# A change to a kernel

A Trainium2 kernel in Tile for eight cores. Each change is traced through the code before it is run; then its result is given, and at the end why.

## The inputs

From the reference program:

~~~python
D_MODEL = 1024
BATCH = 1
SEQ = 1024
DEPTH = 2
N_AB_LAYERS = (DEPTH + 1) // 2
N_C_LAYERS = DEPTH // 2
RG_WIDTH = D_MODEL
RG_BLOCKS = 8
RG_BLOCK_DIM = RG_WIDTH // RG_BLOCKS
RG_CONV = 4
RG_C = 8.0
HG_WIDTH = D_MODEL
HG_HEAD_DIM = 128
HG_HEADS = HG_WIDTH // HG_HEAD_DIM
HG_CHUNK = 64
AB_IN_WIDTH = 2 * RG_WIDTH + 4 * HG_WIDTH
AB_MIX_WIDTH = RG_WIDTH + HG_WIDTH
AB_SPLITS = [RG_WIDTH, 2 * RG_WIDTH, 2 * RG_WIDTH + HG_WIDTH,
             2 * RG_WIDTH + 2 * HG_WIDTH, 2 * RG_WIDTH + 3 * HG_WIDTH]
RW_WIDTH = 2 * D_MODEL
RW_HEAD_DIM = 64
RW_HEADS = RW_WIDTH // RW_HEAD_DIM
RW_LORA = 64
RMS_EPS = 1e-6
GN_EPS = 64e-5
kernel_name = "hybrid_rglru_hgrn2_rwkv7_trunk"
_first_inputs = setup_float32
_narrow_inputs = setup_float32
~~~

The reference program's inputs, by name, type and shape, before any split over the cores:

~~~text
x: bfloat16 [1, 1024, 1024]
ab_norm_g: bfloat16 [1, 1024]
ab_w_in: bfloat16 [1, 1024, 6144]
rg_conv_w: bfloat16 [1, 4, 1024]
rg_conv_b: bfloat16 [1, 1024]
rg_w_a: bfloat16 [1, 8, 128, 128]
rg_b_a: bfloat16 [1, 1024]
rg_w_x: bfloat16 [1, 8, 128, 128]
rg_b_x: bfloat16 [1, 1024]
rg_lambda: bfloat16 [1, 1024]
hg_lb_logits: bfloat16 [2, 1024]
hg_norm_g: bfloat16 [1, 128]
ab_w_out: bfloat16 [1, 2048, 1024]
c_norm_g: bfloat16 [1, 1024]
c_mu: bfloat16 [1, 6, 1024]
c_w_r: bfloat16 [1, 1024, 2048]
c_w_k: bfloat16 [1, 1024, 2048]
c_w_v: bfloat16 [1, 1024, 2048]
c_w_g: bfloat16 [1, 1024, 2048]
c_w0: bfloat16 [1, 2048]
c_w1: bfloat16 [1, 1024, 64]
c_w2: bfloat16 [1, 64, 2048]
c_a0: bfloat16 [1, 2048]
c_a1: bfloat16 [1, 1024, 64]
c_a2: bfloat16 [1, 64, 2048]
c_k_k: bfloat16 [1, 2048]
c_k_a: bfloat16 [1, 2048]
c_r_k: bfloat16 [1, 32, 64]
c_lnx_g: bfloat16 [1, 2048]
c_lnx_b: bfloat16 [1, 2048]
c_w_o: bfloat16 [1, 2048, 1024]
final_g: bfloat16 [1024]
~~~

## The kernel

This version passes the check below. Parts that the changes do not touch are left out, as marked.

~~~python
import math
from contextlib import ExitStack
from concourse import bass, mybir
from concourse import masks as cmasks
BF = mybir.dt.bfloat16
F32 = mybir.dt.float32
AF = mybir.ActivationFunctionType
OP = mybir.AluOpType
G8 = [list(range(8))]
AX = ("core_a", "core_b", "hbm")
W = 130
NEG = -math.exp(-0.5)
def input_shard_spec():
    return {
        "rg_conv_w": (None, None, AX),
        "rg_conv_b": (None, AX),
        "rg_w_a": (None, AX, None, None),
        "rg_b_a": (None, AX),
        "rg_w_x": (None, AX, None, None),
        "rg_b_x": (None, AX),
        "rg_lambda": (None, AX),
        "hg_lb_logits": (None, AX),
# ... lines 23 to 36 left out
PA = [
# ... lines 38 to 45 left out
PB = [
# ... lines 47 to 56 left out
def flat_rows(ap, n):
    nd = len(ap.shape)
    f = ap[tuple(slice(None) for _ in range(nd))].flatten()
    return f.rearrange("(r f) -> r f", r=n)
def kernel(tc, ins, outs):
    nc = tc.nc
    V, S, P, T = nc.vector, nc.scalar, nc.gpsimd, nc.tensor
    pid = nc.partition_id()
    E = mybir.EngineType
    CORE3 = {E.Activation, E.DVE, E.PE, E.Pool}
    def mm(out, lhsT, rhs, start=True, stop=True):
        T.matmul(out, lhsT, rhs, start=start, stop=stop, skip_group_check=True)
    def act(out, in_, func, bias=None, scale=1.0, accum_out=None):
        kw = {}
        if bias is not None:
            kw["bias"] = bias
        if accum_out is not None:
            kw["accum_out"] = accum_out
        S.activation(out, in_, func, scale=scale, **kw)
    def ln_exp():
        S.preload_act_table_set("natural_log_exp_and_others")
    def exp_tanh():
        S.preload_act_table_set("exp_and_others")
    def warm(ps, src, n):
        for _ in range(n):
            mm(ps, ident[:], src)
    def flat(x):
        return x.rearrange("p a b -> p (a b)")
    def blk(x):
        return x.rearrange("p (c t) -> p c t", c=8)
    def blk4(x):
        return x.rearrange("p (c t) -> p c t", c=4)
    def a2a(out, in_, pattern, after=None):
        with tc.collective(replica_groups=G8, shared_outs=[out], sems=1) as cc:
            (recv,) = cc.sems
            inc = cc.remote_dma_broadcast_einops(out, in_, remote_sem=recv, **pattern)
            if after is not None:
                after()
            cc.wait_inc(recv, inc, acquire=[out])
    AG = dict(repeat="R p a f -> S p a R f")
    H = [slice(0, 512), slice(512, 1024)]
    HB = [slice(0, 4), slice(4, 8)]
    st_all = ExitStack()
    with st_all:
# ... lines 101 to 107 left out
        ident = cp.tile([128, 128], BF, name="ident")
        prowA = cp.tile([128, 128], BF, name="prowA")
        prowB = cp.tile([128, 128], BF, name="prowB")
        eps = cp.tile([128, 6], F32, name="eps")
        wrk = [wp.tile([128, 8, 256], BF, name=f"wrk{i}") for i in range(3)]
        wrk.append(wg_.tile([128, 8, 256], BF, name="wrk3"))
        lora1 = wp.tile([128, 8, 128], BF, name="lora1")
        lora2 = wp.tile([128, 256], BF, name="lora2")
        wab = wp.tile([128, 2, 128], BF, name="wab")
        wout = wop.tile([128, 16, 1024], BF, name="wout")
        xown = hp.tile([128, 1024], BF, name="xown")
        xh = hp.tile([8, 1024], BF, name="xh")
        esel = hp.tile([8, W], BF, name="esel")
        ish = hp.tile([128, W], BF, name="ish")
        yg = hp.tile([128, 2, 8, W], BF, name="yg")
        DM = hp.tile([128, 48, 128], BF, name="DM")
        hT = rp.tile([128, 8, W], BF, name="hT")
        lT = rp.tile([128, 8, 128], BF, name="lT")
        xig = rp.tile([128, 8, 128], BF, name="xig")
        GG = [rp.tile([128, 8], F32, name=f"GG{p}") for p in range(2)]
        hc = rp.tile([128, 16], F32, name="hc")
        m2 = cp.tile([128, 256], BF, name="m2")
        mL = cp.tile([128, 128], BF, name="mL")
        ones = cp.tile([128, 128], BF, name="ones")
        obd = cp.tile([128, 128], BF, name="obd")
        obdh = cp.tile([128, 128], BF, name="obdh")
        cbd = cp.tile([128, 128], BF, name="cbd")
        bdm = cp.tile([128, 2, 128], BF, name="bdm")
        esrc = cp.tile([8, 9], BF, name="esrc")
        PC = {}
# ... lines 138 to 142 left out
        pcols = [cp.tile([128, npar[s_]], F32, name=f"pcol{s_}") for s_ in range(2)]
        def col(name, i=0, n=1):
            s_, o = PC[name]
            return pcols[s_][:, o + i : o + i + n]
        def diag(out, cols, n):
            P.affine_select(
                out=out,
                in_=cols.unsqueeze(2).broadcast_to([128, n, 128]),
                compare_op=OP.is_equal,
                fill=0.0,
                base=0,
                pattern=[[0, n], [-1, 128]],
                channel_multiplier=1,
            )
        lwstk, hpstk = ExitStack(), ExitStack()
        hph = hpstk.enter_context(tc.psum_pool(name="hph", bufs=1))
        with lwstk:
            lw = lwstk.enter_context(tc.sbuf_pool(name="l1w", bufs=1))
            win = [lw.tile([128, 8, 128], BF, name=f"win{j}") for j in range(6)]
            xnT = lw.tile([128, 8, 8, 128], BF, name="xnT")
            def ldw(j):
                nc.sync.dma_start(
                    out=win[j][:],
                    in_=ins["ab_w_in"][0, :, bass.ds(pid * 128 + j * 1024, 128)].rearrange("(k p) f -> p k f", p=128),
                )
# ... lines 168 to 171 left out
            ):
                gbc = xp.tile([128, 1024], BF, name="gbc")
                xn = xp.tile([128, 1024], BF, name="xn")
                xo = xp.tile([128, 8, 128], BF, name="xo")
                nc.sync.dma_start(out=xown[:], in_=ins["x"][0, bass.ds(pid * 128, 128), :])
                nc.sync.dma_start(out=gbc[:], in_=ins["ab_norm_g"][0:1, :].broadcast_to([128, 1024]))
                cmasks.make_identity(nc, ident[:])
                P.memset(prowA[:], 0.0)
                for i, v in enumerate((1e-6, 64e-5, 1.0, 1e-18, -math.log(2.0), 0.0)):
# ... lines 181 to 187 left out
                nc.sync.dma_start(out=wab[:, 0, :], in_=ins["rg_w_a"][0, 0])
                nc.sync.dma_start(out=wab[:, 1, :], in_=ins["rg_w_x"][0, 0])
                P.memset(prowB[:], 0.0)
                P.memset(esrc[:], 0.0)
                P.tensor_copy(esrc[:, 1:9], ident[0:8, 0:8])
                cmasks.make_upper_triangular(nc, m2[:, 0:128], val=1.0, diag=False)
                cmasks.make_upper_triangular(nc, m2[:, 128:256], val=1.0, diag=True)
                P.memset(ones[:], 1.0)
                P.memset(ish[:], 0.0)
                P.tensor_copy(ish[:, 2:W], ident[:])
                P.memset(esel[:], 0.0)
                ss = xp.tile([128, 1], F32, name="ss")
                rs = xp.tile([128, 1], F32, name="rs")
                junk = xp.tile([128, 1024], BF, name="junk")
# ... lines 202 to 204 left out
                tps = [xps.tile([128, 4, 128], BF, name="xps") for _ in range(2)]
# ... lines 206 to 211 left out
                wps = xps.tile([128, 512], F32, name="wps")
                warm(wps[:], gbc[:, 0:512], 12)
                S.copy(xo[:, 0:4], tps[0][:])
                V.tensor_copy(xo[:, 4:8], tps[1][:])
                def later():
                    P.memset(win[1][0:1, 0, 0:1], 0.0)
# ... lines 218 to 220 left out
                for name, n in PB:
                    o = PC[name][1]
                    nc.sync.dma_start(out=prowB[o : o + n, :], in_=flat_rows(ins[name], n))
                nc.sync.dma_start(out=xh[:], in_=ins["x"][0].rearrange("(a b) f -> a b f", b=128)[:, 127, :])
                nc.sync.dma_start(out=esel[:, 1:2], in_=esrc[:, bass.ds(pid, 1)])
# ... lines 226 to 244 left out
            hps = [hph.tile([128, 3, W], F32, name=f"hps{i}") for i in range(3)]
            def hview(d):
                return hps[d // 3][:, d % 3, :]
            def hmix(c):
                for d in range(8):
                    for R_ in range(8):
                        mm(hview(d), wout[:, c * 8 + R_, d * 128 : d * 128 + 128], yg[:, c, R_, :], start=False, stop=(R_ == 7 and c == 1))
# ... lines 252 to 255 left out
            ):
                def pt(shape=None, dt=F32):
                    return pp.tile(shape or [128, 512], dt, name="pp")
# ... lines 259 to 261 left out
                dg = lp.tile([128, 4, 128], BF, name="dg")
                diag(dg[:], col("rg_conv_w", 0, 4), 4)
                sc = lp.tile([128, 16], F32, name="sc")
# ... lines 265 to 281 left out
                def proj(j, n):
                    ps = pt()
                    for k in range(8):
                        mm(ps[:], win[j][:, k, :], flat(xnT[:, k])[:, H[n]], start=(k == 0), stop=(k == 7))
                    return ps
                thf = lp.tile([128, 1024], F32, name="thf")
                for n in range(2):
                    ps = proj(3, n)
                    act(thf[:, H[n]], ps[:], AF.Tanh, scale=0.5)
                lf = lp.tile([128, 1024], F32, name="lf")
                ln_exp()
                act(lf[:], thf[:], AF.Ln, scale=sc[:, 8:9], bias=sc[:, 10:11])
                xa = lp.tile([128, 1028], BF, name="xa")
                P.memset(xa[:, 0:4], 0.0)
                ys = lp.tile([128, 2, 8, W], BF, name="ys")
                P.memset(ys[:, :, :, 0:2], 0.0)
                st = lp.tile([128, 8, 128], BF, name="st")
                P.memset(st[:, 0, :], 0.0)
                kf = lp.tile([128, 1024], F32, name="kf")
                cum = lp.tile([128, 1024], F32, name="cum")
# ... lines 302 to 314 left out
                sga = lp.tile([128, 1024], BF, name="sga")
                sgb = lp.tile([128, 1024], BF, name="sgb")
                def silu(dst, n, ps):
                    sg = lp.tile([128, 512], F32, name="sg", tag="sgrr", bufs=2)
                    act(sg[:], ps[:], AF.Tanh, scale=0.5)
                    V.scalar_tensor_tensor(dst[:, H[n]], sg[:], 1.0, ps[:], OP.add, OP.mult)
                xc = lp.tile([128, 1024], BF, name="xc")
# ... lines 322 to 326 left out
                cumn = lp.tile([128, 8, 128], F32, name="cumn")
                cb = blk(cum[:])
                V.tensor_tensor(cumn[:], cb, cb[:, :, 63:64].broadcast_to([128, 8, 128]), OP.subtract)
                gg = lp.tile([128, 8], F32, name="gg")
# ... lines 331 to 333 left out
                thr = lp.tile([128, 1024], F32, name="thr")
                thi = lp.tile([128, 1024], BF, name="thi")
# ... lines 336 to 342 left out
                ep = lp.tile([128, 8, 128], F32, name="ep")
                en = lp.tile([128, 8, 128], F32, name="en")
                tl = lp.tile([128, 1024], F32, name="tl")
                a = lp.tile([128, 1024], F32, name="a", tag="cum")
                asq = lp.tile([128, 1024], F32, name="asq", tag="lf")
                gx = lp.tile([128, 1024], F32, name="gx", tag="thf")
# ... lines 349 to 353 left out
                ki = lp.tile([128, 8, 128], BF, name="ki")
                ke = lp.tile([128, 7, 128], BF, name="ke")
# ... lines 356 to 358 left out
                qd = lp.tile([128, 8, 128], BF, name="qd")
# ... lines 360 to 367 left out
                vn = lp.tile([128, 8, 128], BF, name="vn")
# ... lines 369 to 375 left out
                ken = lp.tile([128, 7, 128], BF, name="ken")
# ... lines 377 to 381 left out
                sT = lp.tile([128, 8, 128], BF, name="sT")
# ... lines 383 to 389 left out
                hsf = lp.tile([128, 1024], F32, name="hsf", tag="lf")
# ... lines 391 to 415 left out
                rrs = []
                for c4 in range(2):
                    o2 = lp.tile([128, 512], BF, name="o2", bufs=2)
# ... lines 419 to 421 left out
                    rr = lp.tile([128, 512], F32, name="rr", tag="sgrr", bufs=2)
# ... lines 423 to 431 left out
                for d in range(8):
                    ds_ = slice(d * 128, d * 128 + 128)
                    mm(hview(d), xown[:, ds_], ish[:], start=(d % 3 == 0), stop=False)
                    mm(hview(d), xh[:, ds_], esel[:], start=False, stop=False)
                wps = pt()
                warm(wps[:], xnT[:, 0, 0:4, :].rearrange("p a b -> p (a b)"), 8)
                hmix(0)
                warm(wps[:], xnT[:, 0, 0:4, :].rearrange("p a b -> p (a b)"), 6)
        h2stk = ExitStack()
        hq = h2stk.enter_context(tc.sbuf_pool(name="hq", bufs=1, side="right"))
        lo = hq.tile([128, 128], BF, name="lo")
        xi = {i: hq.tile([128, 8, 128], BF, name=f"xi{i}") for i in (2, 1, 4, 0, 3)}
        xi[5] = xig
        vstk, tstk = ExitStack(), ExitStack()
        XV = {}
        with tc.psum_pool(name="ph", bufs=1) as ph, tc.manual_schedule(engines=CORE3):
# ... lines 448 to 455 left out
            sps = ph.tile([128, 256], F32, name="sps")
            h2 = hq.tile([128, 8, W], BF, name="h2")
# ... lines 458 to 461 left out
            for d in range(8):
                mm(sps[:, 0:W], ones[:], h2[:, d, :], start=(d == 0), stop=(d == 7))
            rst = hq.tile([128, W], F32, name="rst")
            rsb = hq.tile([128, W], F32, name="rsb")
            act(rst[:], sps[:, 0:W], AF.Ln, scale=1.0 / 1024, bias=eps[:, 0:1])
            act(rsb[:], rst[:], AF.Exp, scale=-0.5)
            u = hq.tile([128, 8, W], BF, name="u")
            dl = hq.tile([128, 8, 128], BF, name="dl")
# ... lines 470 to 473 left out
            def lerp(i):
                for n in range(2):
                    ps = ph.tile([128, 4, 128], F32, name="lerp", bufs=3)
                    for d4 in range(4):
                        d = 4 * n + d4
                        mm(ps[:, d4, :], ident[:], u[:, d, 2:130], start=(d4 == 0), stop=False)
                        mm(ps[:, d4, :], DM[:, i * 8 + d, :], dl[:, d, :], start=False, stop=True)
                    (S.copy if n == 0 else V.tensor_copy)(xi[i][:, HB[n]], ps[:])
# ... lines 482 to 487 left out
            XV[2] = vpb.tile([128, 8, 8, 128], BF, name="xv2")
# ... lines 489 to 499 left out
            for i in (0, 3, 5):
                lerp(i)
                if i != 5:
                    XV[i] = (vp if i == 3 else vpb).tile([128, 8, 8, 128], BF, name=f"xv{i}")
# ... lines 504 to 511 left out
        XV[5] = vgp.tile([128, 8, 8, 128], BF, name="xv5")
        a2a(XV[5][:], xi[5][:], AG)
        el = st_all.enter_context(tc.sbuf_pool(name="el", bufs=1, side="right", reuse_waits="tile"))
        AR = [el.tile([128, 8, 2, 128], BF, name=f"AR{p}") for p in range(2)]
        NB = [el.tile([128, 8, 128], BF, name=f"NB{p}") for p in range(2)]
        KI = [el.tile([128, 8, 128], BF, name=f"KI{p}") for p in range(2)]
        gate = el.tile([128, 2, 1024], BF, name="gate")
        bonv = el.tile([128, 2, 1024], BF, name="bonv")
        rk = el.tile([128, 2, 1024], BF, name="rk")
        VP = el.tile([128, 8, 2, 3, 64], BF, name="VP")
        V.memset(VP[:, :, :, 1, :], 0.0)
        pstk = ExitStack()
        pp = pstk.enter_context(tc.psum_pool(name="pp2", bufs=8))
        pstk.enter_context(tc.manual_schedule(engines=CORE3))
        def proj2(ps, wi, p, xv, n):
            for k in range(8):
                mm(ps[:], wrk[wi][:, k, p * 128 : p * 128 + 128], flat(xv[:, k])[:, H[n]], start=(k == 0), stop=(k == 7))
        def pt2():
            return pp.tile([128, 512], F32, name="pp2")
        kr = [tp.tile([128, 1024], BF, name=f"kr{p}") for p in range(2)]
        ri = [tp.tile([128, 1024], BF, name=f"ri{p}") for p in range(2)]
        tha = [tp.tile([128, 1024], BF, name=f"tha{p}") for p in range(2)]
        Wp = [tp.tile([128, 8, 129], BF, name=f"Wp{p}") for p in range(2)]
        Wn = [tp.tile([128, 8, 128], BF, name=f"Wn{p}") for p in range(2)]
        sss = {}
        order = [(n, p) for n in range(2) for p in range(2)]
        pend = None
        def ssq(item):
            (n_, p_), ksq_ = item
            ps2 = pt2()
            mm(ps2[:], obd[:], ksq_[:])
            sss[(n_, p_)] = ps2
        def kproj(n, p):
            ps = pt2()
            proj2(ps, 0, p, XV[2], n)
            V.tensor_copy(kr[p][:, H[n]], ps[:])
            ksq = tpb.tile([128, 512], BF, name="ksq", bufs=4)
            act(ksq[:], ps[:], AF.Square, scale=col("c_k_k", p))
            return ((n, p), ksq)
        def rinv(n, p):
            rl = tpb.tile([128, 512], F32, name="rl", bufs=2)
            act(rl[:], sss[(n, p)][:], AF.Ln)
            act(ri[p][:, H[n]], rl[:], AF.Exp, scale=-0.5)
        lTf = flat(lT[:])
        k00 = kproj(0, 0)
        k01 = kproj(0, 1)
        th = []
        for p in range(2):
            t_ = tpb.tile([128, 1024], F32, name="th", tag="thcn", bufs=2)
            for n in range(2):
                ps = pt2()
                mm(ps[:], lora2[0:64, p * 128 : p * 128 + 128], lTf[0:64, H[n]])
                act(t_[:, H[n]], ps[:], AF.Tanh, bias=hc[:, p : p + 1], scale=0.5)
            th.append(t_)
        for p in range(2):
            for n in range(2):
                ps = pt2()
                mm(ps[:], lora2[64:128, p * 128 : p * 128 + 128], lTf[64:128, H[n]])
                act(tha[p][:, H[n]], ps[:], AF.Tanh, bias=hc[:, 2 + p : 3 + p], scale=0.5)
        k10 = kproj(1, 0)
        k11 = kproj(1, 1)
        for k_ in (k00, k01):
            ssq(k_)
        ln_exp()
        wsc = []
        for p in range(2):
            cum = tpb.tile([128, 1025], F32, name="cum")
            V.memset(cum[:, 0:1], 0.0)
            V.tensor_tensor_scan(cum[:, 1:1025], ones[:, 0:1].broadcast_to([128, 1024]), th[p][:], 0.0, OP.add, OP.add)
            cb = blk(cum[:, 0:1024])
            mid = cb[:, :, 64:65]
            cn = tpb.tile([128, 8, 129], F32, name="cn", tag="thcn", bufs=2)
            V.tensor_tensor(cn[:, :, 0:128], cb, mid.broadcast_to([128, 8, 128]), OP.subtract)
            V.tensor_tensor(cn[:, :, 128:129], blk(cum[:, 1:1025])[:, :, 127:128], mid, OP.subtract)
            V.tensor_tensor(GG[p][:, 0:7].unsqueeze(2), cb[:, 1:8, 64:65], cb[:, 0:7, 64:65], OP.subtract)
            act(Wp[p][:], cn[:], AF.Exp, scale=0.5 * NEG)
            act(Wn[p][:], cn[:, :, 1:129], AF.Exp, scale=-0.5 * NEG)
            if p == 0:
                rinv(0, 0)
                rinv(0, 1)
            act(GG[p][:, 0:7], GG[p][:, 0:7], AF.Exp, scale=0.5 * NEG)
        def kpart(n, p):
            hn = H[n]
            d_ = {}
            def f1():
                kk = tp.tile([128, 512], BF, name="kk", bufs=2)
                V.tensor_scalar(kk[:], kr[p][:, hn], col("c_k_k", p), None, OP.mult)
                V.scalar_tensor_tensor(kk[:], ri[p][:, hn], 1e12, kk[:], OP.min, OP.mult)
                d_["kk"] = kk
            def f2():
                kk = d_["kk"]
                nb = tp.tile([128, 512], BF, name="nb", bufs=2)
                V.tensor_scalar(nb[:], tha[p][:, hn], -0.5, -0.5, OP.mult, OP.add)
                V.tensor_tensor(nb[:], nb[:], kk[:], OP.mult)
                V.tensor_tensor(NB[p][:, HB[n]], blk4(nb[:]), Wn[p][:, HB[n]], OP.mult)
                V.tensor_tensor(AR[p][:, HB[n], 0, :], blk4(kk[:]), Wp[p][:, HB[n], 0:128], OP.mult)
            def f3():
                kaf = tp.tile([128, 512], BF, name="kaf", bufs=2)
                V.tensor_scalar(kaf[:], tha[p][:, hn], hc[:, 4 + p : 5 + p], hc[:, 6 + p : 7 + p], OP.mult, OP.add)
                V.tensor_tensor(kaf[:], kr[p][:, hn], kaf[:], OP.mult)
                V.tensor_tensor(KI[p][:, HB[n]], blk4(kaf[:]), Wn[p][:, HB[n]], OP.mult)
                V.tensor_tensor(rk[:, p, hn], rk[:, p, hn], kaf[:], OP.mult)
            return [f1, f2, f3]
        def rpart(n, p):
            ps = pt2()
            proj2(ps, 1, p, XV[0], n)
            V.tensor_tensor(AR[p][:, HB[n], 1, :], blk4(ps[:]), Wp[p][:, HB[n], 1:129], OP.mult)
            act(rk[:, p, H[n]], ps[:], AF.Copy, scale=col("c_r_k", p))
        def vpart(ps, c):
            for j in range(2):
                for k in range(8):
                    mm(ps[:, j, :], XV[3][:, k, c + j, :], wrk[2][:, k, :], start=(j == 0 and k == 0), stop=(k == 7))
            for j in range(2):
                S.copy(VP[:, c + j, :, 0:3:2, :], ps[:, j, :].rearrange("p (a h v) -> p a h v", a=2, h=2))
        for n in range(2):
            for p in range(2):
                rpart(n, p)
                if n == 0:
                    for f in kpart(0, p):
                        f()
            if n == 0:
                for k_ in (k10, k11):
                    ssq(k_)
                rinv(1, 0)
                rinv(1, 1)
        for c in (0, 2):
            vpart(pp.tile([128, 2, 256], F32, name="pp2"), c)
# ... lines 639 to 641 left out
        oT = wo2.tile([128, 2, 8, 128], BF, name="oT")
        yT = wo2.tile([128, 2, 1024], BF, name="yT")
        NPQ = 4
        PQ = [[wo2.tile([128, 2, 2, 128], BF, name=f"PQ{i}{h}") for h in range(2)] for i in range(NPQ)]
# ... lines 646 to 648 left out
        St = wo2.tile([128, 2, 2, 128], BF, name="St")
        P.memset(St[:, 0], 0.0)
        late = {}
        def load_late():
# ... lines 653 to 655 left out
            wo = wo3.tile([128, 16, 1024], BF, name="wo")
# ... lines 657 to 661 left out
            fgb = wo3.tile([128, 1024], BF, name="fgb")
            nc.sync.dma_start(out=fgb[:], in_=ins["final_g"][:].unsqueeze(0).broadcast_to([128, 1024]))
            og = wo3.tile([128, 2, 8, 128], BF, name="og")
# ... lines 665 to 670 left out
        ):
            B = [dict() for _ in range(8)]
# ... lines 673 to 675 left out
            def pick(n):
                ca, cd = 50 + n * 0.84, 65 + n * 1.04
                if load[0] + ca <= load[1] + cd:
                    load[0] += ca
                    return 0
                load[1] += cd
                return 1
            def ev(out, in_, n):
                (S.copy if pick(n) == 0 else V.tensor_copy)(out, in_)
            def dve(n):
                load[1] += 65 + n * 1.04
            def hs(h):
                return slice(h * 64, h * 64 + 64)
            def vwin(c, p, h):
                return VP[:, c, p, h : h + 2, :].rearrange("p a b -> p (a b)")
            def pre(c):
                b = B[c]
                def s12(h, which):
                    def f():
                        key = "M1" if which == 0 else "M2"
                        if key not in b:
                            b[key] = ck.tile([128, 2, 2, 256], BF, name=key, bufs=5)
                        src = NB if which == 0 else KI
                        s = psp.tile([128, 2, 256], F32, name="ps")
                        for p in range(2):
                            mm(s[:, p, :], src[p][hs(h), c, :], AR[p][hs(h), c].rearrange("p a b -> p (a b)"), start=(p == 0))
                        dst = b[key][:, :, h]
                        if pick(512) == 0:
                            S.copy(dst, s[:])
                            P.affine_select(
                                out=dst.rearrange("p a (q t) -> p a q t", q=2),
                                in_=dst.rearrange("p a (q t) -> p a q t", q=2),
                                compare_op=OP.is_ge,
                                fill=0.0,
                                base=-1,
                                pattern=[[0, 2], [1, 2], [1, 128]],
                                channel_multiplier=-1,
                            )
                        else:
                            V.tensor_tensor(dst, s[:], m2b, OP.mult)
                    return f
                def s3(h):
                    def f():
                        if "X" not in b:
                            b["X"] = ck.tile([128, 2, 2, 128], BF, name="X", bufs=5)
                        s = psp.tile([128, 2, 128], F32, name="ps")
                        for p in range(2):
                            mm(s[:, p, :], AR[p][hs(h), c, 0, :], NB[p][hs(h), c, :], start=(p == 0))
                        V.tensor_tensor(b["X"][:, :, h], s[:], mLb, OP.mult)
                        dve(256)
                    return f
                def bkf():
                    b["dg"] = ck.tile([128, 2, 128], BF, name="dg", bufs=5)
                    for p in range(2):
                        P.tensor_scalar(b["dg"][:, p, :], ident[:], GG[p][:, c : c + 1], None, OP.mult)
                    b["BK"] = ck.tile([128, 2, 2, 128], BF, name="BK", bufs=5)
                    s = psp.tile([128, 2, 2, 128], F32, name="ps")
                    for p in range(2):
                        mm(s[:, p, 0, :], NB[p][:, c, :], b["dg"][:, p, :], start=(p == 0))
                        mm(s[:, p, 1, :], KI[p][:, c, :], b["dg"][:, p, :], start=False)
                    ev(b["BK"][:], s[:], 512)
                return [s12(0, 0), s3(0), s12(1, 0), s3(1), s12(0, 1), s12(1, 1)], ([bkf] if c < 7 else [])
            def r0(c):
                b = B[c]
                R = prp.tile([128, 2, 2, 128], F32, name="R")
# ... lines 741 to 747 left out
                Rs = ck.tile([128, 2, 2, 128], BF, name="Rs", bufs=5)
                ev(Rs[:], R[:], 512)
                b["Rs"] = Rs
            def level_a(c, lev):
# ... lines 752 to 754 left out
                if lev < 6:
                    nT = psp.tile([128, 2, 2, 128], F32, name="ps")
# ... lines 757 to 759 left out
                    XTn = ck.tile([128, 2, 2, 128], BF, name="XT", bufs=7)
                    ev(XTn[:], nT[:], 512)
                    if lev < 5:
                        nX = psp.tile([128, 2, 2, 128], F32, name="ps")
# ... lines 764 to 766 left out
                        Xn = ck.tile([128, 2, 2, 128], BF, name="Xn", bufs=7)
# ... lines 768 to 771 left out
            def level_b(c, lev):
# ... lines 773 to 777 left out
                if lev < 6:
                    Rn = ck.tile([128, 2, 2, 128], BF, name="Rs", bufs=5)
# ... lines 780 to 786 left out
            def post(c):
                b = B[c]
                def zf():
                    pq_ = b["PQ"]
                    z = psp.tile([128, 2, 128], F32, name="ps")
                    for p in range(2):
                        for h in range(2):
                            mm(z[:, p, :], pq_[h][:, p, 0, :], b["M1"][:, p, h, 128:256], start=(h == 0), stop=(h == 1))
                    b["Z"] = ck.tile([128, 2, 128], BF, name="Z")
                    for p in range(2):
                        V.tensor_tensor(b["Z"][:, p], z[:, p], AR[p][:, c, 1, :], OP.add)
                        dve(128)
                def mf():
                    pq_ = b["PQ"]
                    mt = psp.tile([128, 2, 128], F32, name="ps")
                    for p in range(2):
                        for h in range(2):
                            mm(mt[:, p, h * 64 : h * 64 + 64], pq_[h][:, p, 0, :], b["BK"][:, p, 0, h * 64 : h * 64 + 64], start=(p == 0 and h == 0), stop=True)
                    b["MT"] = ck.tile([128, 2, 128], BF, name="MT")
                    V.tensor_tensor(b["MT"][:], mt[:], b["dg"][:], OP.add)
                    dve(256)
                def sf():
                    pq_ = b["PQ"]
                    s_ = St[:, c % 2]
                    if c < 7:
                        sn = psp.tile([128, 2, 128], F32, name="ps")
                        for p in range(2):
                            for h in range(2):
                                mm(sn[:, p, hs(h)], b["BK"][:, p, 1, :], VP[:, c, p, 2 * h, :], start=(h == 0), stop=False)
                                mm(sn[:, p, hs(h)], b["BK"][:, p, 0, :], pq_[h][:, p, 1, hs(h)], start=False, stop=False)
                            mm(sn[:, p, :], b["MT"][:, p, :], s_[:, p, :], start=False, stop=True)
                        V.tensor_tensor(St[:, (c + 1) % 2], sn[:], bdm[:], OP.mult)
                        dve(256)
                def yf():
                    pq_ = b["PQ"]
                    s_ = St[:, c % 2]
                    y = psp.tile([128, 2, 128], F32, name="ps")
                    for p in range(2):
                        for h in range(2):
                            mm(y[:, p, :], vwin(c, p, h), b["M2"][:, p, h, 128:256], start=(h == 0), stop=False)
                            mm(y[:, p, :], pq_[h][:, p, 1, :], b["M1"][:, p, h, 128:256], start=False, stop=False)
                        mm(y[:, p, :], s_[:, p, :], b["Z"][:, p, :], start=False, stop=True)
                    ev(yT[:, :, c * 128 : c * 128 + 128], y[:], 256)
                return ([mf, zf, sf, yf]) if c < 7 else [zf, yf]
            def gpart(p, n):
                d_ = {}
                def f(j):
                    def g_():
                        if j == 0:
                            d_["ps"] = psp.tile([128, 512], F32, name="ps")
                        ps = d_["ps"]
                        for k in range(2 * j, 2 * j + 2):
                            mm(ps[:], wrk[3][:, k, p * 128 : p * 128 + 128], flat(XV[5][:, k])[:, H[n]], start=(k == 0), stop=(k == 7))
                        if j == 3:
                            sg = ck.tile([128, 512], F32, name="sg", bufs=2)
                            act(sg[:], ps[:], AF.Tanh, scale=0.5)
                            load[0] += 478
                            V.scalar_tensor_tensor(gate[:, p, H[n]], sg[:], 1.0, ps[:], OP.add, OP.mult)
                            dve(512)
                    return g_
                return [f(j) for j in range(4)]
            def bonus(p, n):
                d_ = {}
                def fa():
                    vt_ps = psp.tile([128, 4, 128], F32, name="ps")
                    for c4 in range(4):
                        c = 4 * n + c4
                        mm(vt_ps[:, c4, :], vwin(c, p, 0), ident[:], start=(c4 == 0), stop=False)
                        mm(vt_ps[:, c4, :], vwin(c, p, 1), ident[:], start=False, stop=True)
                    d_["vt"] = ck.tile([128, 512], BF, name="vt", bufs=2)
                    ev(d_["vt"][:], flat(vt_ps[:]), 512)
                def fb():
                    ps2 = psp.tile([128, 512], F32, name="ps")
                    mm(ps2[:], obdh[:], rk[:, p, H[n]])
                    V.tensor_tensor(bonv[:, p, H[n]], ps2[:], d_["vt"][:], OP.mult)
                    dve(512)
                return [fa, fb]
            def gn(c0, nc_):
# ... lines 865 to 867 left out
                def fa():
                    yc = psp.tile([128, 2, w_], F32, name="ps")
                    for p in range(2):
                        mm(yc[:, p, :], cbd[:], yT[:, p, sl], start=(p == 0))
                    y2 = ck.tile([128, 2, w_], BF, name="y2", bufs=2)
                    act(y2[:], yc[:], AF.Square)
                    load[0] += 478
                    d_.update(yc=yc, y2=y2)
                def fb():
                    vs = psp.tile([128, 2 * w_], F32, name="ps")
                    mm(vs[:], obd[:], flat(d_["y2"][:]))
                    rl = ck.tile([128, 2, w_], F32, name="rlg", bufs=1)
                    act(flat(rl[:]), vs[:], AF.Ln, scale=1.0 / 64, bias=eps[:, 1:2])
                    act(rl[:], rl[:], AF.Exp, scale=-0.5)
                    load[0] += 1000
                    yn = ck.tile([128, 2, w_], BF, name="yn", bufs=1)
                    V.tensor_tensor(yn[:], d_["yc"][:], rl[:], OP.mult)
                    dve(512)
                    d_["yn"] = yn
                def fc():
                    yn = d_["yn"]
                    for p in range(2):
                        V.tensor_scalar(yn[:, p], yn[:, p], hc[:, 8 + p : 9 + p], hc[:, 10 + p : 11 + p], OP.mult, OP.add)
                    V.tensor_tensor(yn[:], yn[:], bonv[:, :, sl], OP.add)
                    V.tensor_tensor(oT[:, :, c0 : c0 + nc_, :], yn[:].rearrange("p a (b c) -> p a b c", b=nc_), gate[:, :, sl].rearrange("p a (b c) -> p a b c", b=nc_), OP.mult)
                    load[1] += 1200
                return [fa, fb, fc]
            start = [(7 * c) // 3 for c in range(8)]
            queue = []
            def put(fs_, step):
                queue.extend((step * 6, f) for f in fs_)
            pres = [pre(c) for c in range(8)]
            for f in pres[0][0] + pres[1][0]:
                f()
            for c in (4, 6):
                vpart(psp.tile([128, 2, 256], F32, name="ps"), c)
            put(pres[0][1], start[2] - 1)
            put(pres[2][0], start[2] - 1)
            put(kpart(1, 0), start[3])
            put(pres[1][1], start[3] - 1)
            put(pres[3][0], start[3] - 1)
            put(kpart(1, 1), start[4] - 2)
            put(pres[2][1] + pres[4][0], start[4] - 1)
            put(pres[3][1] + pres[5][0], start[5] - 1)
# ... lines 912 to 918 left out
            def pop(pos):
                n_, cnt, best = 0, 0, 0
                for dl_, _ in queue:
                    cnt += 1
                    left = max(1, dl_ - pos)
                    best = max(best, -(-cnt // left))
                for _ in range(best):
                    if queue:
                        queue.pop(0)[1]()
# ... lines 928 to 955 left out
        ):
            fo = [po.tile([128, 512], F32, name=f"fo{n}") for n in range(2)]
            fs = fp.tile([128, 2], F32, name="fs")
            mine = fp.tile([128, 1024], BF, name="mine")
# ... lines 960 to 962 left out
            wps = po.tile([128, 512], F32, name="wps")
            warm(wps[:], wo[:, 0, 0:512], 10)
            for n in range(2):
# ... lines 966 to 968 left out
                jk = fp.tile([128, 512], BF, name="jk", bufs=2)
                act(jk[:], fo[n][:], AF.Square, accum_out=fs[:, n : n + 1])
            f1 = fp.tile([128, 1], F32, name="f1")
            V.tensor_tensor(f1[:], fs[:, 0:1], fs[:, 1:2], OP.add)
            f2 = fp.tile([128, 1], F32, name="f2")
# ... lines 974 to 977 left out
            fin_ = fp.tile([128, 8, 1024], BF, name="fin_")
# ... lines 979 to 981 left out
~~~

## The check

Each version is built for the chip and then run in the instruction-level simulator with its race detector on. The run must end, and the outputs must be finite and agree with the reference within bounds. A version can fail by a data race, a semaphore race, a deadlock, NaN or inf, wrong values, a read of memory that it has not written, or a refusal by the build. The simulator fills memory that was never written with NaN and refuses most reads of bytes that still belong to an earlier tile. Tile gives a tile its slot at its first write; tiles of one tag take their slots in the order in which the code first writes them, while other ready work may be reordered; a deadlock over slots is found when the kernel is built.

## Change 1, to the kernel above

~~~diff
--- before.py
+++ after.py
@@ -185,6 +185,8 @@
                     P.dma_start(out=prowA[o : o + n, :], in_=flat_rows(ins[name], n))
                 ldw(3)
                 ldw(0)
+                nc.sync.dma_start(out=xh[:], in_=ins["x"][0].rearrange("(a b) f -> a b f", b=128)[:, 127, :])
+                nc.sync.dma_start(out=esel[:, 1:2], in_=esrc[:, bass.ds(pid, 1)])
                 nc.sync.dma_start(out=wab[:, 0, :], in_=ins["rg_w_a"][0, 0])
                 nc.sync.dma_start(out=wab[:, 1, :], in_=ins["rg_w_x"][0, 0])
                 P.memset(prowB[:], 0.0)
@@ -210,7 +212,7 @@
                         kk_ = n * 4 + k
                         T.transpose(tps[n][:, k, :], xn[:, kk_ * 128 : kk_ * 128 + 128], ident[:])
                 wps = xps.tile([128, 512], F32, name="wps")
-                warm(wps[:], gbc[:, 0:512], 12)
+                warm(wps[:], gbc[:, 0:512], 8)
                 S.copy(xo[:, 0:4], tps[0][:])
                 V.tensor_copy(xo[:, 4:8], tps[1][:])
                 def later():
@@ -221,8 +223,6 @@
                 for name, n in PB:
                     o = PC[name][1]
                     nc.sync.dma_start(out=prowB[o : o + n, :], in_=flat_rows(ins[name], n))
-                nc.sync.dma_start(out=xh[:], in_=ins["x"][0].rearrange("(a b) f -> a b f", b=128)[:, 127, :])
-                nc.sync.dma_start(out=esel[:, 1:2], in_=esrc[:, bass.ds(pid, 1)])
                 for k in range(4):
                     nc.sync.dma_start(
                         out=wout[:, 4 * k : 4 * k + 4, :],
@@ -284,6 +284,10 @@
                     for k in range(8):
                         mm(ps[:], win[j][:, k, :], flat(xnT[:, k])[:, H[n]], start=(k == 0), stop=(k == 7))
                     return ps
+                for d in range(8):
+                    ds_ = slice(d * 128, d * 128 + 128)
+                    mm(hview(d), xown[:, ds_], ish[:], start=(d % 3 == 0), stop=False)
+                    mm(hview(d), xh[:, ds_], esel[:], start=False, stop=False)
                 thf = lp.tile([128, 1024], F32, name="thf")
                 for n in range(2):
                     ps = proj(3, n)
@@ -413,6 +417,8 @@
                         mm(ps[:, c, :], st[:, cc, :], qd[:, cc, :], start=False, stop=True)
                     ops.append(ps)
                 ln_exp()
+                wps = pt()
+                warm(wps[:], flat(xnT[:, 0])[:, 0:512], 9)
                 rrs = []
                 for c4 in range(2):
                     o2 = lp.tile([128, 512], BF, name="o2", bufs=2)
@@ -429,14 +435,7 @@
                     V.tensor_tensor(ys[:, 1, c4 * 4 : c4 * 4 + 4, 2:W], ops[c4][:], rr[:].rearrange("p (a b) -> p a b", a=4), OP.mult)
                 V.tensor_copy(ys[:, 1, 1:8, 1:2], ys[:, 1, 0:7, W - 1 : W])
                 a2a(yg[:, 1], ys[:, 1], dict(rearrange="R p S f -> S p R f"))
-                for d in range(8):
-                    ds_ = slice(d * 128, d * 128 + 128)
-                    mm(hview(d), xown[:, ds_], ish[:], start=(d % 3 == 0), stop=False)
-                    mm(hview(d), xh[:, ds_], esel[:], start=False, stop=False)
-                wps = pt()
-                warm(wps[:], xnT[:, 0, 0:4, :].rearrange("p a b -> p (a b)"), 8)
                 hmix(0)
-                warm(wps[:], xnT[:, 0, 0:4, :].rearrange("p a b -> p (a b)"), 6)
         h2stk = ExitStack()
         hq = h2stk.enter_context(tc.sbuf_pool(name="hq", bufs=1, side="right"))
         lo = hq.tile([128, 128], BF, name="lo")
@@ -461,6 +460,8 @@
                 act(h2[:, 3 * i : 3 * i + nd, :], hps[i][:, 0:nd], AF.Square)
             for d in range(8):
                 mm(sps[:, 0:W], ones[:], h2[:, d, :], start=(d == 0), stop=(d == 7))
+            wps2 = ph.tile([128, 4, 128], F32, name="lerp", bufs=3)
+            warm(flat(wps2[:]), wout[:, 0, 0:512], 10)
             rst = hq.tile([128, W], F32, name="rst")
             rsb = hq.tile([128, W], F32, name="rsb")
             act(rst[:], sps[:, 0:W], AF.Ln, scale=1.0 / 1024, bias=eps[:, 0:1])
@@ -516,8 +517,8 @@
         NB = [el.tile([128, 8, 128], BF, name=f"NB{p}") for p in range(2)]
         KI = [el.tile([128, 8, 128], BF, name=f"KI{p}") for p in range(2)]
         gate = el.tile([128, 2, 1024], BF, name="gate")
-        bonv = el.tile([128, 2, 1024], BF, name="bonv")
         rk = el.tile([128, 2, 1024], BF, name="rk")
+        bonv = rk
         VP = el.tile([128, 8, 2, 3, 64], BF, name="VP")
         V.memset(VP[:, :, :, 1, :], 0.0)
         pstk = ExitStack()
@@ -544,7 +545,7 @@
         def kproj(n, p):
             ps = pt2()
             proj2(ps, 0, p, XV[2], n)
-            V.tensor_copy(kr[p][:, H[n]], ps[:])
+            S.copy(kr[p][:, H[n]], ps[:])
             ksq = tpb.tile([128, 512], BF, name="ksq", bufs=4)
             act(ksq[:], ps[:], AF.Square, scale=col("c_k_k", p))
             return ((n, p), ksq)
@@ -557,39 +558,52 @@
         k01 = kproj(0, 1)
         th = []
         for p in range(2):
-            t_ = tpb.tile([128, 1024], F32, name="th", tag="thcn", bufs=2)
+            t_ = tp.tile([128, 1025], F32, name="th", bufs=2)
+            V.memset(t_[:, 0:1], 0.0)
             for n in range(2):
                 ps = pt2()
                 mm(ps[:], lora2[0:64, p * 128 : p * 128 + 128], lTf[0:64, H[n]])
-                act(t_[:, H[n]], ps[:], AF.Tanh, bias=hc[:, p : p + 1], scale=0.5)
+                act(t_[:, 1 + 512 * n : 513 + 512 * n], ps[:], AF.Tanh, bias=hc[:, p : p + 1], scale=0.5)
             th.append(t_)
         for p in range(2):
             for n in range(2):
                 ps = pt2()
                 mm(ps[:], lora2[64:128, p * 128 : p * 128 + 128], lTf[64:128, H[n]])
                 act(tha[p][:, H[n]], ps[:], AF.Tanh, bias=hc[:, 2 + p : 3 + p], scale=0.5)
+        def wpart(n, p):
+            cum = th[p]
+            o_ = 512 * n
+            V.tensor_tensor_scan(
+                cum[:, o_ + 1 : o_ + 513],
+                ones[:, 0:1].broadcast_to([128, 512]),
+                cum[:, o_ + 1 : o_ + 513],
+                0.0 if n == 0 else cum[:, 512:513],
+                OP.add,
+                OP.add,
+            )
+            cb = blk4(cum[:, o_ : o_ + 512])
+            mid = cb[:, :, 64:65]
+            cn = tp.tile([128, 4, 129], F32, name="cn", bufs=2)
+            V.tensor_tensor(cn[:, :, 0:128], cb, mid.broadcast_to([128, 4, 128]), OP.subtract)
+            V.tensor_tensor(cn[:, :, 128:129], blk4(cum[:, o_ + 1 : o_ + 513])[:, :, 127:128], mid, OP.subtract)
+            ca = blk(cum[:, 0:1024])
+            g_ = slice(0, 3) if n == 0 else slice(3, 7)
+            g1 = slice(1, 4) if n == 0 else slice(4, 8)
+            V.tensor_tensor(GG[p][:, g_].unsqueeze(2), ca[:, g1, 64:65], ca[:, g_, 64:65], OP.subtract)
+            act(Wp[p][:, HB[n]], cn[:], AF.Exp, scale=0.5 * NEG)
+            act(Wn[p][:, HB[n]], cn[:, :, 1:129], AF.Exp, scale=-0.5 * NEG)
+            act(GG[p][:, g_], GG[p][:, g_], AF.Exp, scale=0.5 * NEG)
         k10 = kproj(1, 0)
         k11 = kproj(1, 1)
-        for k_ in (k00, k01):
+        for k_ in (k00, k01, k10, k11):
             ssq(k_)
         ln_exp()
-        wsc = []
-        for p in range(2):
-            cum = tpb.tile([128, 1025], F32, name="cum")
-            V.memset(cum[:, 0:1], 0.0)
-            V.tensor_tensor_scan(cum[:, 1:1025], ones[:, 0:1].broadcast_to([128, 1024]), th[p][:], 0.0, OP.add, OP.add)
-            cb = blk(cum[:, 0:1024])
-            mid = cb[:, :, 64:65]
-            cn = tpb.tile([128, 8, 129], F32, name="cn", tag="thcn", bufs=2)
-            V.tensor_tensor(cn[:, :, 0:128], cb, mid.broadcast_to([128, 8, 128]), OP.subtract)
-            V.tensor_tensor(cn[:, :, 128:129], blk(cum[:, 1:1025])[:, :, 127:128], mid, OP.subtract)
-            V.tensor_tensor(GG[p][:, 0:7].unsqueeze(2), cb[:, 1:8, 64:65], cb[:, 0:7, 64:65], OP.subtract)
-            act(Wp[p][:], cn[:], AF.Exp, scale=0.5 * NEG)
-            act(Wn[p][:], cn[:, :, 1:129], AF.Exp, scale=-0.5 * NEG)
-            if p == 0:
-                rinv(0, 0)
-                rinv(0, 1)
-            act(GG[p][:, 0:7], GG[p][:, 0:7], AF.Exp, scale=0.5 * NEG)
+        rinv(0, 0)
+        wpart(0, 0)
+        rinv(0, 1)
+        wpart(0, 1)
+        rinv(1, 0)
+        rinv(1, 1)
         def kpart(n, p):
             hn = H[n]
             d_ = {}
@@ -612,8 +626,7 @@
                 V.tensor_tensor(KI[p][:, HB[n]], blk4(kaf[:]), Wn[p][:, HB[n]], OP.mult)
                 V.tensor_tensor(rk[:, p, hn], rk[:, p, hn], kaf[:], OP.mult)
             return [f1, f2, f3]
-        def rpart(n, p):
-            ps = pt2()
+        def rpart(ps, n, p):
             proj2(ps, 1, p, XV[0], n)
             V.tensor_tensor(AR[p][:, HB[n], 1, :], blk4(ps[:]), Wp[p][:, HB[n], 1:129], OP.mult)
             act(rk[:, p, H[n]], ps[:], AF.Copy, scale=col("c_r_k", p))
@@ -623,17 +636,20 @@
                     mm(ps[:, j, :], XV[3][:, k, c + j, :], wrk[2][:, k, :], start=(j == 0 and k == 0), stop=(k == 7))
             for j in range(2):
                 S.copy(VP[:, c + j, :, 0:3:2, :], ps[:, j, :].rearrange("p (a h v) -> p a h v", a=2, h=2))
-        for n in range(2):
-            for p in range(2):
-                rpart(n, p)
-                if n == 0:
-                    for f in kpart(0, p):
-                        f()
-            if n == 0:
-                for k_ in (k10, k11):
-                    ssq(k_)
-                rinv(1, 0)
-                rinv(1, 1)
+        for p in range(2):
+            rpart(pt2(), 0, p)
+            for f in kpart(0, p):
+                f()
+        r1 = tp.tile([128, 2, 512], F32, name="r1")
+        for p in range(2):
+            ps = pt2()
+            proj2(ps, 1, p, XV[0], 1)
+            S.copy(r1[:, p, :], ps[:])
+        def rlate(p):
+            def f():
+                V.tensor_tensor(AR[p][:, 4:8, 1, :], blk4(r1[:, p, :]), Wp[p][:, 4:8, 1:129], OP.mult)
+                V.tensor_scalar(rk[:, p, 512:1024], r1[:, p, :], col("c_r_k", p), None, OP.mult)
+            return f
         for c in (0, 2):
             vpart(pp.tile([128, 2, 256], F32, name="pp2"), c)
         pstk.close()
@@ -641,7 +657,7 @@
         wo2 = st_all.enter_context(tc.sbuf_pool(name="wo2", bufs=1, side="right"))
         oT = wo2.tile([128, 2, 8, 128], BF, name="oT")
         yT = wo2.tile([128, 2, 1024], BF, name="yT")
-        NPQ = 4
+        NPQ = 3
         PQ = [[wo2.tile([128, 2, 2, 128], BF, name=f"PQ{i}{h}") for h in range(2)] for i in range(NPQ)]
         for i in range(NPQ):
             for h in range(2):
@@ -717,7 +733,7 @@
                 def s3(h):
                     def f():
                         if "X" not in b:
-                            b["X"] = ck.tile([128, 2, 2, 128], BF, name="X", bufs=5)
+                            b["X"] = ck.tile([128, 2, 2, 128], BF, name="X", bufs=3)
                         s = psp.tile([128, 2, 128], F32, name="ps")
                         for p in range(2):
                             mm(s[:, p, :], AR[p][hs(h), c, 0, :], NB[p][hs(h), c, :], start=(p == 0))
@@ -757,14 +773,14 @@
                     for p in range(2):
                         for h in range(2):
                             mm(nT[:, p, h, :], Xc[:, p, h, :], xt_[:, p, h, :])
-                    XTn = ck.tile([128, 2, 2, 128], BF, name="XT", bufs=7)
+                    XTn = ck.tile([128, 2, 2, 128], BF, name="XT", bufs=6)
                     ev(XTn[:], nT[:], 512)
                     if lev < 5:
                         nX = psp.tile([128, 2, 2, 128], F32, name="ps")
                         for p in range(2):
                             for h in range(2):
                                 mm(nX[:, p, h, :], xt_[:, p, h, :], Xc[:, p, h, :])
-                        Xn = ck.tile([128, 2, 2, 128], BF, name="Xn", bufs=7)
+                        Xn = ck.tile([128, 2, 2, 128], BF, name="Xn", bufs=5)
                         ev(Xn[:], nX[:], 512)
                         b["Xc"] = Xn
                     b["XT"] = XTn
@@ -838,7 +854,7 @@
                         for k in range(2 * j, 2 * j + 2):
                             mm(ps[:], wrk[3][:, k, p * 128 : p * 128 + 128], flat(XV[5][:, k])[:, H[n]], start=(k == 0), stop=(k == 7))
                         if j == 3:
-                            sg = ck.tile([128, 512], F32, name="sg", bufs=2)
+                            sg = ck.tile([128, 512], F32, name="sg", bufs=1)
                             act(sg[:], ps[:], AF.Tanh, scale=0.5)
                             load[0] += 478
                             V.scalar_tensor_tensor(gate[:, p, H[n]], sg[:], 1.0, ps[:], OP.add, OP.mult)
@@ -853,7 +869,7 @@
                         c = 4 * n + c4
                         mm(vt_ps[:, c4, :], vwin(c, p, 0), ident[:], start=(c4 == 0), stop=False)
                         mm(vt_ps[:, c4, :], vwin(c, p, 1), ident[:], start=False, stop=True)
-                    d_["vt"] = ck.tile([128, 512], BF, name="vt", bufs=2)
+                    d_["vt"] = ck.tile([128, 512], BF, name="vt", bufs=1)
                     ev(d_["vt"][:], flat(vt_ps[:]), 512)
                 def fb():
                     ps2 = psp.tile([128, 512], F32, name="ps")
@@ -869,7 +885,7 @@
                     yc = psp.tile([128, 2, w_], F32, name="ps")
                     for p in range(2):
                         mm(yc[:, p, :], cbd[:], yT[:, p, sl], start=(p == 0))
-                    y2 = ck.tile([128, 2, w_], BF, name="y2", bufs=2)
+                    y2 = ck.tile([128, 2, w_], BF, name="y2", bufs=1)
                     act(y2[:], yc[:], AF.Square)
                     load[0] += 478
                     d_.update(yc=yc, y2=y2)
@@ -899,16 +915,29 @@
             pres = [pre(c) for c in range(8)]
             for f in pres[0][0] + pres[1][0]:
                 f()
-            for c in (4, 6):
-                vpart(psp.tile([128, 2, 256], F32, name="ps"), c)
-            put(pres[0][1], start[2] - 1)
+            def wl_(p):
+                return lambda: wpart(1, p)
+            def vlate(c):
+                d_ = {}
+                def f(j):
+                    def g_():
+                        if j == 0:
+                            d_["ps"] = psp.tile([128, 2, 256], F32, name="ps")
+                        ps = d_["ps"]
+                        for k in range(4 * (j % 2), 4 * (j % 2) + 4):
+                            mm(ps[:, j // 2, :], XV[3][:, k, c + j // 2, :], wrk[2][:, k, :], start=(j == 0 and k == 0), stop=(k == 7))
+                        if j == 3:
+                            for i in range(2):
+                                S.copy(VP[:, c + i, :, 0:3:2, :], ps[:, i, :].rearrange("p (a h v) -> p a h v", a=2, h=2))
+                                load[0] += 264
+                    return g_
+                return [f(j) for j in range(4)]
             put(pres[2][0], start[2] - 1)
+            put([wl_(0), wl_(1), rlate(0), rlate(1)], start[3] - 1)
             put(kpart(1, 0), start[3])
-            put(pres[1][1], start[3] - 1)
-            put(pres[3][0], start[3] - 1)
-            put(kpart(1, 1), start[4] - 2)
-            put(pres[2][1] + pres[4][0], start[4] - 1)
-            put(pres[3][1] + pres[5][0], start[5] - 1)
+            put(pres[0][1] + pres[3][0] + pres[1][1], start[3] - 1)
+            put(vlate(4) + kpart(1, 1) + pres[4][0] + pres[2][1], start[4] - 1)
+            put(vlate(6) + pres[5][0] + pres[3][1], start[5] - 1)
             put([load_late, exp_tanh] + gpart(0, 0) + gpart(1, 0) + gpart(0, 1) + gpart(1, 1) + [ln_exp], start[6] - 1)
             put(pres[4][1] + pres[6][0], start[6] - 1)
             put(bonus(0, 0) + bonus(1, 0) + pres[5][1], start[7] - 1)
~~~

### Trace

1. The diff, hunk by hunk.
   - Hunk 1 moves the DMA loads of `xh` and `esel[:, 1:2]` up, to just after `ldw(0)`.
   - Hunk 2 cuts `warm(wps[:], gbc[:, 0:512], 12)` to 8.
   - Hunk 3 drops those two DMAs from their old place after the `PB` loop.
   - Hunks 4 to 6 move the `xown`/`xh` matmuls into `hps` ahead of `thf`, and add or drop `warm` calls on a `pt()` tile.
   - Hunk 7 adds a `warm` on a `lerp` PSUM tile.
   - Hunk 8 makes `bonv = rk`. Hunk 9 moves the `kr` copy from VectorE to ScalarE.
   - Hunk 10 makes the decay scan in place in `th`, split by half in `wpart(n, p)`, and makes all four `ssq` and `rinv` early.
   - Hunks 11 and 12 split `rpart`, with `r1` holding the second half and `rlate` finishing it.
   - Hunk 13 sets `NPQ = 3`; hunks 14, 15 and 16 to 18 cut `X`, `XT`, `Xn`, `sg`, `vt` and `y2` slots.
   - Hunk 19 queues `wpart(1, p)`, `rlate`, `vlate` and reorders the deadlines.

2. Hunk 1, `xh`. The line `nc.sync.dma_start(out=xh[:], in_=ins["x"][0]...)` reads only a kernel input and writes the whole of `xh`. The first reader is the later `mm(hview(d), xh[:, ds_], esel[:], ...)`. Nothing else printed writes `xh`, so this move is sound.

3. Hunk 1, `esel`. The moved line is `nc.sync.dma_start(out=esel[:, 1:2], in_=esrc[:, bass.ds(pid, 1)])`. Its source is an SBUF tile, `esrc`, not an input. Who writes `esrc` before it? The printed writers are `P.memset(esrc[:], 0.0)` and `P.tensor_copy(esrc[:, 1:9], ident[0:8, 0:8])`. In the new order the text runs: `ldw(3)`, `ldw(0)`, `xh` DMA, `esel` DMA, two `wab` DMAs, `P.memset(prowB[:], 0.0)`, `P.memset(esrc[:], 0.0)`, `P.tensor_copy(esrc[:, 1:9], ...)`. Both writers now stand after the read.

4. Could a hidden line write `esrc` earlier? Lines 181 to 187 are partly left out; their ends show as the `prowA` DMA loop and the `ldw` calls. The `eps` memsets and the `PA` loads sit there. A full memset of `esrc` follows as its initialisation, so an earlier fill would have no purpose. On the printed lines `esrc` has no writer before the DMA.

5. Would dependency tracking repair the order? Tracking is by program order of accesses: the DMA has no earlier write to depend on, and the later memset becomes a write after a read, which waits for the DMA rather than preceding it. A tile gets its slot at its first write, so at this read `esrc` has not even been given contents. For core 0 the read is column 0, for core 7 column 7; all eight columns are equally unwritten. The DMA thus reads never-written bytes on every core and every schedule.

6. The destination has the same problem. `P.memset(esel[:], 0.0)` remains below, after `P.memset(ish...)`. Earlier it preceded the DMA, which then put one column over the zeros. Now it follows the DMA, so it covers `esel[:, 1:2]` with zeros. Then `mm(hview(d), xh[:, ds_], esel[:], start=False, stop=False)` adds nothing to column 1, and the previous token's residual is lost on cores 1 to 7. Even if the source read were harmless, the shift input `u` at column 1 would be wrong there. This is a second, later fault with finite values.

7. Hunks 4 to 6. `hps` holds three tiles of 3×130 fp32, 1560 bytes, one bank each. `start=(d % 3 == 0)` clears at d = 0, 3, 6, and d = 1, 2, 4, 5, 7 find clear bits and overwrite. No other matmul touches those banks before `hmix`, whose matmuls all have `start=False`. The operands `xown`, `ish` are written earlier. Fine. The removed warm calls produced data nobody read.

8. Hunk 7. `wps2` uses tag `lerp` with 3 slots and has no reader, so it is released after its ten matmuls; the source `wout[:, 0, 0:512]` is a loaded weight. Nothing is lost.

9. Hunk 8. Does `bonv = rk` destroy data still needed? `fb` reads `rk[:, p, H[n]]` through `mm(ps2[:], obdh[:], ...)`, then VectorE writes the same slice from `ps2`, ordered through the PSUM tile. Each slice is used by one bonus only. The writer `rlate` and the `f3` of `kpart(1, p)` are queued earlier than the bonuses. It closes.

10. Hunk 10, indices. For n = 0 the scan covers columns 1 to 512 with seed 0.0; for n = 1 columns 513 to 1024 with seed `cum[:, 512:513]`. Column 0 is set by `V.memset(t_[:, 0:1], 0.0)`. The tanh outputs go to 1:513 and 513:1025, width 512 each. `GG` for n = 0 takes chunk middles 1 to 3 minus 0 to 2, the last column being 3·128+64 = 448, already scanned; for n = 1, columns 3 to 6 with middles 4 to 7. Columns 0 to 6 are all covered, as `bkf` needs for c < 7. In `cn`, chunk column 128 comes from the next column after the chunk, index 512 at most for n = 0. The values agree with the old full scan.

11. Hunks 11 and 12. `r1` is written on ScalarE from PSUM, and `rlate(p)` reads `Wp[p][:, 4:8, 1:129]` after `wl_(0), wl_(1)` in the queue, with `kpart(1, 0)` behind. `rk[:, p, 512:1024]` is written by `rlate` before `f3` multiplies it. Order holds.

12. Hunk 19, `vlate`. For j = 0, 1 the row is 0 with k 0 to 3 then 4 to 7; for j = 2, 3 row 1. `start` is set only at j = 0, k = 0, so row 1 finds clear bits and overwrites. The copies run at j = 3. `pres[0][1]` moves from deadline 3 to 6 with `start = [0, 2, 4, 7, 9, 11, 14, 16]`; its use lies in the omitted driving loop, as do the uses of `PQ` and of the reduced `X`, `Xn`, `XT` slots in `level_a` and `level_b`. Those stay undecided.

13. Weighing. Steps 3 to 5 give a read of `esrc` before any write, near the start of the kernel, on every core and independent of scheduling. Step 6 gives wrong values, met only later. The undecided slot counts would matter only if a build-time deadlock arose, and no printed line shows one. The forecast is a failure by reading memory that was never written.

Verdict before the run: it reads memory that it has not written, or goes out of bounds (chance of passing: 4 in 100).

### Result

The version read memory that it had not written, or went out of bounds.

~~~text
concourse.bass_interp.WorkerFailure: Worker process crashed during simulation: 1 (exit code 1), 2 (exit code 1), 3 (exit code 1), 4 (exit code 1), 5 (exit code 1), 6 (exit code 1), 7 (exit code 1), 8 (exit code 1)
Worker 1 raised RuntimeError: Attempt to read data for sbuf tensor esrc_150 (id: 37) accessed memory that's uninitialized
(The other workers' errors are in this exception's `raised`, and on stderr.)
~~~

## Trying a fix

Steps 3 to 5 found this: the message's `esrc_150` is the source of the `esel[:, 1:2]` DMA that hunk 1 moved above both `esrc` writers. Workers 1 to 8 all crash there. The DMA must follow `P.memset(esel[:], 0.0)`, which also cures step 6.

~~~diff
--- before.py
+++ after.py
@@ -187,5 +187,4 @@
                 ldw(0)
                 nc.sync.dma_start(out=xh[:], in_=ins["x"][0].rearrange("(a b) f -> a b f", b=128)[:, 127, :])
-                nc.sync.dma_start(out=esel[:, 1:2], in_=esrc[:, bass.ds(pid, 1)])
                 nc.sync.dma_start(out=wab[:, 0, :], in_=ins["rg_w_a"][0, 0])
                 nc.sync.dma_start(out=wab[:, 1, :], in_=ins["rg_w_x"][0, 0])
@@ -199,4 +198,5 @@
                 P.tensor_copy(ish[:, 2:W], ident[:])
                 P.memset(esel[:], 0.0)
+                nc.sync.dma_start(out=esel[:, 1:2], in_=esrc[:, bass.ds(pid, 1)])
                 ss = xp.tile([128, 1], F32, name="ss")
                 rs = xp.tile([128, 1], F32, name="rs")
~~~

The DMA now follows the memset and copy that fill `esrc` and the memset of `esel`, so Tile makes it wait for all three, and its column survives until the matmuls before `thf`. The `xh` load stays early. No tile or space is added. What remains is a fault the first one hid: the reduced slots such as `X`, `Xn` and `NPQ = 3` rest on left-out loops, though the build passed before the simulation crashed. Chance of passing: 88 in 100.

The patched version passed the check.

The run confirms the order: the read of unwritten bytes is gone and the outputs agree, though the patched version was not run on a chip. The patch cures the fault. The `esel` load gives up its place beside `ldw(0)`; writing `esrc` and clearing `esel` between `cmasks.make_identity(nc, ident[:])` and `ldw(0)` would have kept it. "Workers 1 to 8 all crash there": all eight exited, but only Worker 1's error is printed. The forecast's hidden fault did not appear.

## Why change 1 failed

The rule that decides the case is Tile's: dependencies follow the order of accesses in the code, so in code without a loop or a manual dependency a read is not made to wait for a writer that stands below it. Before the change the DMA stood after the `PB` loop, below both writers of its source and below the clear of its destination.

A chip would be harmed by the code alone: `esel` would end all zero, so `mm(hview(d), xh[:, ds_], esel[:], start=False, stop=False)` adds no previous-token row on the seven cores with a nonzero `pid` (not run).

The trace in hindsight. Step 3 decided it, with step 5 giving why no dependency repairs the order. Step 6's second fault is real in the failing version; the patched version lacks it, since its `esel` memset precedes the DMA.
Step 12 puts the uses of `PQ` and of the tiles of `pres[0][1]` in left-out lines, but `mf` and `sf` in `post` read `b["PQ"]`, `b["dg"]` and `b["BK"]` in printed lines; what is left out is when they run and which `PQ` pair a chunk takes.
Step 13's claim that the slot counts matter only through a deadlock is false for `NPQ`: the `PQ` tiles are allocated once and reused by the code itself, so a reuse that stands too early in the code would give wrong values.
Step 4's absence of an `esrc` write in left-out lines was a guess; the message bears it out for the bytes read. The slot cuts that step 12 left open (`NPQ`, `X`, `Xn`, `XT`) are kept by the patched version, so the check passes with them.

To carry over. When a DMA or any other access is moved earlier, check that the writes that fill its on-chip source, and any write to its destination that it is meant to follow, stand above the new place in the code, because Tile orders dependent accesses as the code writes them.
